# A change to a kernel

A Trainium2 kernel in raw Bass. Each change is traced through the code before it is run; then its result is given, and at the end why.

## The inputs

From the reference program:

~~~python
D_MODEL = 1024
BATCH = 1
SEQ = 256
DEPTH = 1
N_HEADS_ATTN = 8
HEAD_DIM = 64
D_ATTN = N_HEADS_ATTN * HEAD_DIM
Q_BLOCK = 128
D_SSM = D_MODEL // 2
SSM_GROUP = 16
N_SSM_GROUPS = D_SSM // SSM_GROUP
SSM_STATE = 64
DT_MIN = 1e-3
DT_MAX = 1e-1
N_EXPERT_GROUPS = 4
EXPERTS_PER_GROUP = 8
N_EXPERTS = N_EXPERT_GROUPS * EXPERTS_PER_GROUP
TOP_K = 2
D_EXPERT = D_MODEL // 4
D_IN_PROJ = 3 * D_ATTN + N_HEADS_ATTN + D_SSM + 2 * D_MODEL
EPS = 1e-6
NEG_INF = -1e30
DEPTH_2 = 2
N_MIXERS = 2
MEM_LEN = 256
MEM_HEADS = 4
MEM_WIDTH = MEM_HEADS * HEAD_DIM
MIX_WIDTH = D_MODEL - MEM_WIDTH
CONV_WIDTH = 31
MOBA_HEADS = MIX_WIDTH // HEAD_DIM
MOBA_BLOCK = 256
MOBA_TOPK = 3
Q_CHUNK = 64
N_GROUPS = 4
EXPERT_TOPK = 2
D_EXPERT_2 = 512
LN_EPS = 1e-5
DEEPNORM_ALPHA = (2 * DEPTH_2) ** 0.25
DEEPNORM_BETA = (8 * DEPTH_2) ** -0.25
N_CONV_LAYERS = (DEPTH_2 + 1) // 2
N_MOBA_LAYERS = DEPTH_2 // 2
_drawn_inputs = setup_inputs
def setup_inputs(seed=0):
    out = dict(first_inputs(seed))
    for name, value in second_inputs(seed + 1).items():
        if name != "x":
            out[name + "_2"] = value
    return out
def setup_inputs(seed=0):
    import zlib
    import numpy as np
    out = dict(_drawn_inputs(seed))
    spreads = {}
    factors = {'norm_mix_g': 3.116,
     'q_norm_g': 8.0,
     'k_norm_g': 5.363,
     'ssm_A_re': 64.0,
     'ssm_B_re': 3.074,
     'ssm_C_re': 2.871,
     'b_router_group': 12.714,
     'b_router_expert': 14.719,
     'conv_dw_b_2': 5.36,
     'conv_ln_g_2': 74.06,
     'conv_ln_b_2': 71.112,
     'b_rg_2': 7.703,
     'b_re_2': 21.683,
     'norm_ffn_g': 3.304}
    for name, (base, spread) in spreads.items():
        noise = np.random.default_rng([zlib.crc32(name.encode()), seed]).standard_normal(out[name].shape)
        drawn = base * np.exp(spread * noise) if base else spread * noise
        out[name] = __import__('jax').numpy.asarray(drawn.astype(out[name].dtype))
    for name, factor in factors.items():
        out[name] = (out[name] * factor).astype(out[name].dtype)
    return out
~~~

## The kernel

This version passes the check below. Parts that the changes do not touch are left out, as marked.

~~~python
from collections import namedtuple
from contextlib import ExitStack
import numpy as np
import concourse.bass as bass
from concourse import mybir
ALU = mybir.AluOpType
ACT = mybir.ActivationFunctionType
AX = mybir.AxisListType
F32 = mybir.dt.float32
I32 = mybir.dt.int32
P = 128
D = 1024
KD = D // P
# ... lines 14 to 16 left out
NE, NG, EPG = 32, 4, 8
NR = NG + NE
TOP_K = 2
GROUP = {"e1": 4, "e2": 2, "e3": 2}
CAPS = {e: P // x for e, x in GROUP.items()}
STEPS = {e: NE // x for e, x in GROUP.items()}
PASSES = {e: T // c - 1 for e, c in CAPS.items()}
ITEMS = {e: TOP_K * T // c for e, c in CAPS.items()}
NOVF = max(ITEMS.values())
# ... lines 26 to 38 left out
KEYS_AT, VALUES_AT = 2, 3
TAPS = 31
MIX = 768
# ... lines 42 to 68 left out
CHUNKS = [n for part in STREAM for n in part] + ["memkv"]
PLACES = ((0, 1, 2), (3, 4, 5, 0, 2, 1), (0, 1, 2, 3, 4, 5))
FIRST_LOADS = {"e1": (0, 1, 2, 3, 4, 5, 10, 11, 6, 7, 8, 9), "e2": (3, 4, 5, 0, 2, 1), "e3": (1, 2, 3, 4, 0, 5)}
def build(nc, ins, out):
    ctx = ExitStack()
    with ctx:
        _build(ctx, nc, ins, out)
def _build(ctx, nc, ins, out):
# ... lines 77 to 79 left out
    def flag(name):
        if name not in sems:
            sems[name] = ctx.enter_context(nc.semaphore(name))
        return sems[name]
# ... lines 84 to 87 left out
    x_sb = sb("x_sb", [P, TH, D])
# ... lines 89 to 95 left out
    before = sb("before", [P, P])
# ... lines 97 to 100 left out
    rows = sb("rows", [P, 2, D])
# ... lines 102 to 128 left out
    h_tok = at(0, TH, D)
# ... lines 130 to 176 left out
    xh = at(0, TH, D)
# ... lines 178 to 195 left out
    mem_tok = at(9216, TH, D)
# ... lines 197 to 223 left out
    square_junk = at(14336, D)
    qk_sq = at(13312, TH, 1024)
    tiles = {"e1": (S, Sw, SwT, xg, sg, hT, PT_buf[:, :, :, :].rearrange("p a b t -> p (a b t)"), at(8992, 256)),
             "e2": (nF[:, :].rearrange("p (a h c) -> p a h c", a=1, h=TH), at(11648, 2, TH, P), vec[:, 512:768], at(12160, 1, KD, P),
                    vec[:, 0:512], at(13184, 4, P), at(14208, D), at(13696, 512))}
    tiles["e3"] = tiles["e2"]
    rest = (tiles["e2"][6], at(13184, D))
    r_over = at(10656, NE, max(PASSES.values()))
# ... lines 232 to 234 left out
    def router_tiles(home):
        def part(off, *dims):
            a = home[:, off:off + int(np.prod(dims))]
            return a if len(dims) == 1 else a.rearrange("p (a b) -> p a b", b=dims[1])
        return RouterTiles(part(0, TH, NR), part(72, TH, NG), part(80, TH, NG),
                           *(part(88 + 8 * n, TH, NG) for n in range(4)),
                           *(part(120 + 2 * n, TH) for n in range(13)),
                           *(part(160 + 64 * n, TH, NE) for n in range(6)),
                           part(600, NE), part(640, 2 * NOVF + 2), part(680, NOVF),
                           *(part(700 + NE * n, NE) for n in range(3)),
                           *(part(800 + NOVF * NE * n, NOVF, NE) for n in range(2)),
                           *(part(1824 + NE // 2 * n, NE // 2) for n in range(2)),
                           part(544, TH, 8), part(560, TH))
    routed = {"e1": router_tiles(at(8192, 1856)), "e2": router_tiles(rows[:, :, :].rearrange("p r d -> p (r d)"))}
# ... lines 249 to 289 left out
    use2("F")
# ... lines 291 to 327 left out
    plan_moe("e2")
    before_moe["e2"] = list(uses)
    plan_turn("x3T", 4)
    for th in range(TH):
        use2("mv1", th)
    use2("qm3")
    for n in range(3):
        use2("mq", n)
    plan_attention("at3m", 4)
    for n in range(3):
        use2("mk", n)
    for th in range(TH):
        use(("mv0", th), th)
    plan_attention("at3", 12, 1)
    for n in range(4):
        use(("res3", n), (0, 1, 4, 5)[n])
    plan_moe("e3")
    before_moe["e3"] = list(uses)
    def open_bank(pe, *name):
        b, m = plan[name]
        if m:
            pe.wait_ge(bank_free[b], m)
        return b
    def close_bank(ins, *name):
        ins.then_inc(bank_full[plan[name][0]], 1)
    def full(eng, *name):
        b, m = plan[name]
        eng.wait_ge(bank_full[b], m + 1)
        return psum[:, b, :]
    def read_out(ins, *name):
        ins.then_inc(bank_free[plan[name][0]], 1)
    def evacuated(eng, *name):
        b, m = plan[name]
        eng.wait_ge(bank_free[b], m + 1)
    last_use = {"u": ("u", 1), "q": ("q", 1), "k": ("k", 1), "v": ("v", 1), "glu": ("glu", 1), "pa": ("pa", 3),
                "ps": ("ps", 3), "wo0": ("res1", 3), "wo1": ("res1", 3), "c3": ("qm2",),
                "w2o0": ("res2", 3), "w2o1": ("res2", 3), "m0": ("mq", 1), "m1": ("mk", 0), "m2": ("mk", 2),
                "m3": ("mv0", 1), "m4": ("qm3",), "w3o0": ("res3", 3), "w3o1": ("res3", 3)}
    for n in range(4):
        last_use[f"g{n}"] = ("gate", 2 * n + 1)
    for n in range(3):
        last_use[f"c{n}"] = ("conv", 2 * n + 1)
    EXTRA_SLOT = 2 * NSLOT
    ROWS_SLOT = EXTRA_SLOT + 4
    X_SLOT = ROWS_SLOT + 1
# ... lines 373 to 378 stand in the diff
    holder = [None] * NSLOT
    where, moe_loads, moe_used, moe_after = {}, {}, {}, {}
    for part, (names, width) in enumerate(zip(STREAM, (3, NSLOT, NSLOT))):
        for n, c in enumerate(names):
            s = PLACES[part][n % width]
            where[c] = (s, loads[2 * s], holder[s] or (moe_uses[2 * s], moe_uses[2 * s + 1]))
            loads[2 * s] += 1
            holder[s] = c
        e = f"e{part + 1}"
        moe_loads[e], moe_used[e], moe_after[e] = list(loads), list(moe_uses), list(holder)
        holder = [None] * NSLOT
        for s in range(ALL_SLOTS):
            if s >= ROWS_SLOT and s != UP_SLOT:
                n = 0 if part else 4
            elif part:
# ... lines 394 to 400 stand in the diff
        if isinstance(prior, str):
            full(sp, *last_use[prior])
        else:
            for half in range(2):
                if prior[half]:
                    sp.wait_ge(used[2 * s + half], prior[half] + SEED)
        sp.dma_start(ring[:, s, :], ins["stream"][CHUNKS.index(c)]).then_inc(loaded[2 * s], 16)
    def chunk(pe, c, inner):
        s, before_, _ = where[c]
        pe.wait_ge(loaded[2 * s], 16 * (before_ + 1))
        return ring[:, s, :].rearrange("p (k n) -> p k n", n=inner)
    def moe_slots(e, u):
        if e == "e1":
            return ([((6, ROWS_SLOT)[u], 1, 0), ((7, X_SLOT)[u], 1, 0)] + [((8 + n, ARENA_SLOTS[n])[u], 1, 0) for n in range(2)]
                    + [(hs, 2, u) for hs in (10, 11, 0, 1, 4, 5, 2, 3)])
        return [((2 * w, EXTRA_SLOT + 2 * w)[u], 1, 0) for w in range(2)] + [(2 * w, 2, u) for w in range(2, 6)]
    def moe_view(e, hs):
        if hs == ROWS_SLOT:
            return rows[:, :, :].rearrange("p r d -> p (r d)")
        if hs in ARENA_SLOTS:
            return at(4096 + 2048 * ARENA_SLOTS.index(hs), 2048)
        if hs == X_SLOT:
            return x_sb[:, :, :].rearrange("p h d -> p (h d)")
        return ring[:, hs // 2, (hs % 2) * 2048:(hs % 2) * 2048 + (2 if e == "e1" else 4) * 1024]
    def half_slot(e, u, w, half):
        if w == UP_AHEAD and half == 0:
            return (2 * w, UP_SLOT)[u], 1, 0
        hs, per, at_u = moe_slots(e, u)[w]
        return hs + half, per, at_u
    def last_half(e, u, w):
        hs, per, at_u = moe_slots(e, u)[w]
        return hs + (e != "e1"), per, at_u
    def half_view(hs):
        if hs == UP_SLOT:
            return at(8192, SLOT // 2)
        return ring[:, hs // 2, (hs % 2) * 2048:(hs % 2 + 1) * 2048]
    def moe_steps(e):
        return [e + n for n in (("_sel",) + (() if e == "e1" else ("_tok",)) + ("_gd", "_d21", "_split")) + (() if e == "e1" else ("_rest0", "_rest1", "_parts")) + ("_items",) + (("_tap_col",) if e == "e1" else ())]
    def normed(ln, e):
        return [ln + "_add0", ln + "_add1", ln + "_var0", e + "_tok0", ln + "_add2", ln + "_add3", ln + "_var1", e + "_tok1a"]
    milestones = {
        "vec": ["x_ms0", "h_tok0", "x_ms1", "h_tok1", "ssm_adt", "ssm_angle", "ssm_powers2", "ssm_state0",
                "ssm_state1", "qk_ms", "f_abs", "qk_tok", "logf"] + [f"ssm_state{n}" for n in range(2, 2 * NQ)] + ["y_ssm", "x1_0", "x1_1", "x1_ms0", "e1_tok0", "x1_2", "x1_3", "x1_ms1", "e1_tok1a", "e1_tok"] + moe_steps("e1")
        + ["e1_sum", "x2_0", "e1_sum1", "x2_1"] + [f"glu_in{n}" for n in range(MT - 1)] + ["conv_done", "conv_off1", "conv_off2", f"glu_in{MT - 1}"]
        + [f"conv_off{n}" for n in range(VEC_TILES + 1, MT)] + ["conv_sum", "sq_sum", "conv_var"]
        + normed("ln21", "e2") + moe_steps("e2") + ["e2_sum", "ln22_var0", "ln22_off0", "x3_0", "ln22_var1", "ln22_off1", "x3_1"] + normed("ln31", "e3") + moe_steps("e3")
# ... lines 447 to 462 left out
    def before_layer(e, name):
        return sum(per_step[name] * (STEPS[x] + (name in ahead)) for x in GROUP if x < e)
    SEED = 1
    def moe_wait(eng, e, name, value):
        eng.wait_ge(flag("moe_" + name), value + (before_layer(e, name) + SEED))
    heads_before = {"at1": 0, "at2": 8, "at3m": 12, "at3": 16}
    def attn_wait(eng, name, what, value):
        per_unit = 1 if what == "logits" else 2
        eng.wait_ge(flag("attn_" + what), per_unit * (value + heads_before[name]))
    def attention_unit(n, causal):
        return n // 2, n % 2, (P if causal and n % 2 == 0 else T)
    OVF_PE = 5
    OVF_VEC = 11
    block = ctx.enter_context(nc.Block())
    small_sem = flag("constants_loaded")
    NSMALL = 2
    @block.sync
    def _(sp):
        for th in range(TH):
            sp.dma_start(x_sb[:, th, :], ins["x"][th * P:(th + 1) * P, :]).then_inc(flag(f"x_loaded{th}"), 16)
        sp.dma_start(vec[:, :], ins["vec"]).then_inc(flag("vec_loaded"), 16)
        first = ins["stream"][CHUNKS.index("u")]
        sp.dma_start(ring[:, where["u"][0], 0:SLOT // 2], first[:, 0:SLOT // 2]).then_inc(flag("u_first_rows"), 16)
        sp.dma_start(ring[:, where["u"][0], SLOT // 2:SLOT], first[:, SLOT // 2:SLOT]).then_inc(loaded[2 * where["u"][0]], 16)
        for jj in range(4):
            r = slice(32 * jj, 32 * jj + 32)
            for c_ in range(2):
                own = ins["b_blk"][c_].rearrange("p (q j) s -> p q j s", q=NQ)[r, :, jj, :]
                sp.dma_start(b_rows[r, c_, :, :], own).then_inc(flag("b_loaded"), 16)
        sp.dma_start(wf[:, :, :], ins["wf"]).then_inc(small_sem, 16)
        sp.dma_start(brow[:, :], ins["brow"].partition_broadcast(P)).then_inc(small_sem, 16)
        sp.dma_start(gain_rows[:, :], ins["rows"][0:7, :].rearrange("r (k p) -> (r k) p", p=P)).then_inc(flag("gain_rows"), 16)
        sp.dma_start(wr[:, :, :], ins["wr"][0]).then_inc(flag("router_w1"), 16)
        for c in STREAM[0][1:]:
            load_chunk(sp, c)
        for part, e in enumerate(("e1", "e2", "e3")):
            if part == 0:
                full(sp, "y", NQ - 1)
                sp.dma_start(wr_own, ins["wr"][1]).then_inc(flag("router_w2"), 16)
            base = moe_used[e]
            X = GROUP[e]
            last = STEPS[e] // 2 - 1
            def load_group(u, step, i, more=True, freed_first=False):
                slots = moe_slots(e, u)
                if e == "e1":
                    def four_gates_behind():
                        for w in range(X):
                            hs = moe_slots(e, 1 - u)[w][0]
                            sp.wait_ge(used[hs], i + (base[hs] + u + SEED))
# ... lines 512 to 521 stand in the diff
                def gates_behind():
                    for half in range(2):
                        for w in range(2):
                            hs = moe_slots(e, 1 - u)[w][0]
                            sp.wait_ge(used[hs + half], i + (base[hs + half] + u + SEED))
                            load_half(w, hs + half, step + 1, half)
                    hs = half_slot(e, 1 - u, UP_AHEAD, 0)[0]
                    sp.wait_ge(used[hs], i + (base[hs] + u + SEED))
                    load_half(UP_AHEAD, hs, step + 1, 0)
                if more and freed_first:
                    gates_behind()
                for part_ in range(1, 3):
                    for half in range(2):
                        for w in (2 * part_, 2 * part_ + 1):
                            if (w, half) != (UP_AHEAD, 0):
                                hs, per, at_u = half_slot(e, u, w, half)
                                sp.wait_ge(used[hs], i * per + (base[hs] + at_u + SEED))
                                load_half(w, hs, step, half)
                if more and not freed_first:
                    gates_behind()
            def load_half(w, hs, step, half):
                expert = step * X + w % X
                src = ins[e + ("_gate", "_up", "_down")[w // X]][expert, :, half * 2048:(half + 1) * 2048]
                sp.dma_start(half_view(hs), src).then_inc(loaded[hs], 16)
            def load_expert(w, hs, step):
                expert = step * X + w % X
                sp.dma_start(moe_view(e, hs), ins[e + ("_gate", "_up", "_down")[w // X]][expert, :, :]).then_inc(loaded[hs], 16)
            def load_next_gates():
                for half in range(2):
                    for w in range(2):
                        hs = moe_slots(e, 1)[w][0] + half
                        if base[hs]:
                            sp.wait_ge(used[hs], base[hs] + SEED)
                        load_half(w, hs, 1, half)
            if e == "e3":
                load_next_gates()
            w_mem = ins["stream"][CHUNKS.index("memkv")].rearrange("p (k n) -> p k n", n=512)
            def load_early():
                full(sp, "at1", "pv", 3)
                load_expert(0, ROWS_SLOT, 1)
                full(sp, "memT", 3)
                sp.dma_start(w_memv, w_mem[:, :, 256:512]).then_inc(flag("mem_w_loaded"), 16)
            for n, w in enumerate(FIRST_LOADS[e]):
                if e == "e2" and n == 4:
                    sp.wait_ge(flag("conv_out"), MT)
                    load_next_gates()
# ... lines 568 to 572 left out
                if e == "e1":
                    load_expert(w, hs, 0)
# ... lines 575 to 582 left out
            if e == "e1":
                for w, hs in zip((2, 3), ARENA_SLOTS):
                    load_expert(w, hs, 1)
# ... lines 586 to 588 left out
                load_expert(1, X_SLOT, 1)
            if e == "e1":
# ... lines 591 to 595 left out
                load_group(1, STEPS[e] - 1, last, more=False)
            else:
                for n in range(1, STEPS[e]):
                    load_group(n % 2, n, n // 2, more=n < STEPS[e] - 1, freed_first=n <= 2 * ORDER_TURNS)
            if e == "e3":
                after(sp, "vec", "e3_items")
                for r in range(2):
                    sp.dma_start(rows[:, r, :], ins["rows"][7 + r:8 + r, :].partition_broadcast(P)).then_inc(flag("rows7"), 16)
            after(sp, "vec", e + "_items")
            n = sp.value_load(ovf[0:1, 2 * NOVF:2 * NOVF + 1], min_val=0, max_val=ITEMS[e])
            with sp.If(n > 0):
                with sp.Fori(0, n) as k:
                    expert = sp.value_load(ovf[0:1, bass.ds(k + NOVF, 1)], min_val=0, max_val=NE - 1)
                    for w in range(3):
                        hs, per, _ = moe_slots(e, 0)[w * X]
                        for hs_ in (hs,) if e == "e1" else (hs, hs + 1):
                            sp.wait_ge(used[hs_], moe_used[e][hs_] + STEPS[e] // 2 * per + SEED)
                        sp.wait_ge(flag(e + "_ovf_pe"), k * OVF_PE + (2, 2, 4)[w])
                        sp.dma_start(moe_view(e, hs), ins[e + ("_gate", "_up", "_down")[w]][expert, :, :]).then_inc(
                            flag(e + f"_ovf_loaded{w}"), 16)
                sp.wait_ge(flag("moe_sum_ready"), int(e[1]))
            if part < 2:
                for c in STREAM[part + 1]:
# ... lines 619 to 621 left out
        for cols, name in ((slice(0, 512), "x_final1"), (slice(512, D), "x_final")):
            after(sp, "vec", name)
            sp.dma_start(out[P:2 * P, cols], x_sb[:, 1, cols]).then_inc(flag("stored"), 16)
        sp.wait_ge(flag("stored"), 48)
    @block.gpsimd
    def _(po):
# ... lines 628 to 634 left out
        step(po.affine_select(out=ident[:, :], in_=ident[:, :], compare_op=ALU.not_equal, fill=1.0, base=0,
                              pattern=[[-1, P]], channel_multiplier=1))
# ... lines 637 to 651 left out
        step(po.affine_select(out=before[:, :], in_=before[:, :], compare_op=ALU.is_gt, fill=0.0, base=0,
                              pattern=[[1, P]], channel_multiplier=-1))
# ... lines 654 to 699 left out
        def centred_router(n):
            w = routers[n - 1]
            evacuated(po, f"e{n - 1}sums")
            step(po.tensor_scalar(wr_sums[:, 0:NR], wr_sums[:, 0:NR], -1.0 / D, None, ALU.mult))
# ... lines 704 to 720 left out
        for cols in (slice(0, PAD), slice(SPAN - STACK, SPAN)):
            step(po.memset(spans[:, :, cols], 0.0))
# ... lines 723 to 726 left out
    def _(pe):
# ... lines 728 to 748 left out
        def to_T(w, cols, name, rhs, K=KD):
            b = open_bank(pe, *name)
            for n, c in enumerate(cols):
# ... lines 752 to 763 left out
        def attention(name, heads, qT, kT, v, causal, forget=False, between=iter(()), fill=lambda n: 4):
            nbuf, buf = buffers(name)
            LAG = nbuf // 2
            for n in range(heads + LAG + 1):
                if n < heads:
                    p, th, W = attention_unit(n, causal)
                    banks = [open_bank(pe, name, "score", n, j) for j in range(2)]
                    for j, b in enumerate(banks):
                        r = slice(j * HD, (j + 1) * HD)
# ... lines 773 to 775 left out
                    if forget:
                        for j, b in enumerate(banks):
                            r = slice(j * HD, (j + 1) * HD)
# ... lines 779 to 805 left out
        def to_T_steps(w, cols, name, rhs, K=KD, at_once=1):
            b = open_bank(pe, *name)
            for n, c in enumerate(cols):
                for k in range(K):
                    last = mm(psum[:, b, n * T:(n + 1) * T], w[:, k, c * P:(c + 1) * P], rhs[:, k, :],
                              start=(k == 0), stop=(k == K - 1))
                    if (n, k) == (len(cols) - 1, K - 1):
# ... lines 813 to 822 left out
        def residual(name, chunks, lhs, e, tok):
            w = [chunk(pe, c, D) for c in chunks]
# ... lines 825 to 841 left out
        def moe(e, tok):
            S, Sw, SwT, xg, sg, hT, og, hh = tiles[e]
            F = 2 if e == "e1" else 4
            FW = F * P
            X, CAP, OV = GROUP[e], CAPS[e], OVF_VEC
            lbase = moe_loads[e]
# ... lines 848 to 899 left out
            close_bank(last, e + "count")
            b = open_bank(pe, e + "rank")
            mm(copies(b, 0, NE), before[:, :], repeated(sel[:, 0, :], NE), start=True, stop=True)
            mm(copies(b, 1, NE), ones[:, :], repeated(sel[:, 0, :], NE), start=True, stop=False)
            last = mm(copies(b, 1, NE), before[:, :], repeated(sel[:, 1, :], NE), start=False, stop=True)
            close_bank(last, e + "rank")
            if e != "e3":
                close_bank(column_sums(1), e + "sums")
            if e != "e1":
                after(pe, "vec", e + "_tok")
                residual_start(3)
            idle_products(1, {"e1": 0, "e2": 0, "e3": 2}[e])
            for b in (4, 7):
                pe.wait_ge(bank_free[b], before_moe[e][b])
            def gather(par, half):
                for k in range(4):
                    for th in range(TH):
                        last = mm(psum[:, (4, 7)[half], k * P:(k + 1) * P], tok[:, th, (4 * half + k) * P:(4 * half + k + 1) * P],
                                  S[:, par, th, :], start=(th == 0), stop=(th == TH - 1))
                last.then_inc(flag(("moe_gathA", "moe_gathB")[half]), 1)
            def gather_parts(par, half):
                if e == "e1":
                    return gather(par, half)
                after(pe, "vec", e + "_parts")
                for k in range(4):
                    cols = slice((4 * half + k) * P, (4 * half + k + 1) * P)
                    for n in range(3):
                        for th in range(TH):
                            last = mm(psum[:, (4, 7)[half], k * P:(k + 1) * P], parts[n][th][:, cols], S_half[:, par, th, :],
                                      start=(n == 0 and th == 0), stop=(n == 2 and th == TH - 1))
                last.then_inc(flag(("moe_gathA", "moe_gathB")[half]), 1)
            moe_wait(pe, e, "S", 1)
            gather(0, 0)
            gather(0, 1)
            after(pe, "vec", e + "_split")
            for b in (5, 6):
                pe.wait_ge(bank_free[b], before_moe[e][b])
            def memory_keys():
                wait_T("memT")
                pe.wait_ge(flag("mem_w_loaded"), 2 * 16)
                to_T(w_memk, (0, 1), ("memk",), memT)
            def memory_values():
                b = open_bank(pe, "memv")
                for th in range(TH):
                    for k in range(KD):
# ... lines 945 to 951 stand in the diff
                views = [moe_view(e, s[0]) for s in slots]
                if e != "e1":
                    chosen = pe.value_load(split[0:1, 0, bass.ds(i * 2 + u, 1)], min_val=0, max_val=SLOT)
                    up_chosen = pe.value_load(split[0:1, 1, bass.ds(i * 2 + u, 1)], min_val=0, max_val=6 * SLOT) if u else chosen
# ... lines 956 to 963 stand in the diff
                    memory_values()
                moe_wait(pe, e, "xgA", c(1))
                for g in range(2):
                    if keys and g == 0:
                        evacuated(pe, "memk")
                    if values and g == 1:
                        evacuated(pe, "memv")
                    if g == 0:
                        moe_wait(pe, e, "hT", c(0))
                    else:
                        moe_wait(pe, e, "SwT", c(0))
                    for x in range(X):
                        arrived(X * g + x)
                    wv = [views[X * g + x].rearrange("p (k n) -> p k n", k=KD) for x in range(X)]
                    for k in range(KD):
                        if g == 0 and k == 4:
                            moe_wait(pe, e, "xgB", c(1))
                        if e != "e1" and k == 4:
                            for x in range(X):
                                arrived(X * g + x, 1)
                        for n in blocks:
                            r = slice(n * BLOCK, (n + 1) * BLOCK)
                            if e == "e1":
                                w = wv[n][:, k, :]
                            elif n:
                                w = half_view(half_slot(e, u, X * g + (n == 1), k // 4)[0])[:, k % 4 * FW:(k % 4 + 1) * FW]
                            else:
                                w = ring_flat[:, bass.ds((up_chosen if g and k < 4 else chosen) + (first_at[g] + k * FW), FW)]
                            last = mm(psum[r, 5 + g, 0:FW], xg[:, u % PICKED[e], k, r], w, start=(k == 0), stop=(k == KD - 1))
                            if e == "e1" and k == KD - 1:
                                last.then_inc(used[slots[X * g + n][0]], 1)
                            elif e != "e1" and k % 4 == 3 and n in (1, 3):
                                last.then_inc(used[half_slot(e, u, X * g + (n == 1), k // 4)[0]], 1)
                moe_wait(pe, e, "S", c(4, 2))
                moe_wait(pe, e, "outA", c(0))
                gather_parts(1 - u, 0)
                moe_wait(pe, e, "h", c(1))
                for f in range(F):
                    last = pe.transpose(psum[:, 5, f * P:(f + 1) * P], hh[:, f * P:(f + 1) * P], ident[:, :])
                last.then_inc(flag("moe_T"), 1)
                moe_wait(pe, e, "outB", c(0))
                gather_parts(1 - u, 1)
                for th in range(TH):
                    last = pe.transpose(psum[:, 6, th * P:(th + 1) * P], Sw[:, u, th, :], ident[:, :])
                last.then_inc(flag("moe_Sw"), 1)
                moe_wait(pe, e, "hT", c(1))
# ... lines 1010 to 1016 stand in the diff
                    elif half == 0:
                        for x in range(X):
                            arrived(2 * X + x, 1)
                    for f in fs:
                        for n in blocks:
                            r = slice(n * BLOCK, (n + 1) * BLOCK)
                            if e == "e1":
                                w = wv[n][:, f, half * 512:(half + 1) * 512]
                            elif n:
                                w = wv[n == 1][:, f, half * 512:(half + 1) * 512]
# ... lines 1027 to 1033 stand in the diff
                        last.then_inc(flag("moe_down"), 1)
                moe_wait(pe, e, "SwT", c(1))
                moe_wait(pe, e, "outA", c(1))
                for th in range(TH):
                    for half in range(2):
                        if half and th == 0:
                            moe_wait(pe, e, "outB", c(1))
                        last = mm(psum[:, 2 * th + half, :], SwT[:, th * P:(th + 1) * P], og[:, half * 512:(half + 1) * 512],
                                  start=False, stop=False, skip_group_check=True)
                        if half == 0:
                            last.then_inc(flag("moe_scattered_bank"), 1)
# ... lines 1045 to 1051 stand in the diff
                        step_(u, i)
            moe_wait(pe, e, "xgA", STEPS[e] + 1)
            moe_wait(pe, e, "xgB", STEPS[e] + 1)
            ovp, ovv = flag(e + "_ovf_pe"), flag(e + "_ovf_vec")
            after(pe, "vec", e + "_items")
            n = pe.value_load(ovf[0:1, 2 * NOVF:2 * NOVF + 1], min_val=0, max_val=ITEMS[e])
            with pe.If(n > 0):
                with pe.Fori(0, n) as k_:
                    pe.wait_ge(ovv, k_ * OV + 4)
                    for half, b in enumerate((4, 7)):
                        for k in range(4):
                            for th in range(TH):
                                mm(psum[:, b, k * P:(k + 1) * P], tok[:, th, (4 * half + k) * P:(4 * half + k + 1) * P],
                                   S[:, 0, th, :], start=(th == 0), stop=(th == TH - 1))
                    for th in range(TH):
                        last = pe.transpose(psum[:, 6, th * P:(th + 1) * P], Sw[:, 0, th, :], ident[:, :])
                    last.then_inc(ovp, 1)
                    pe.wait_ge(ovv, k_ * OV + 7)
                    for g in range(2):
                        pe.wait_ge(flag(e + f"_ovf_loaded{g}"), k_ * 16 + 16)
                        wv = moe_view(e, moe_slots(e, 0)[X * g][0]).rearrange("p (k n) -> p k n", k=KD)
                        for k in range(KD):
                            last = mm(psum[:, 5 + g, 0:FW], xg[:, 0, k, :], wv[:, k, :], start=(k == 0), stop=(k == KD - 1))
                    last.then_inc(ovp, 1)
                    pe.wait_ge(ovv, k_ * OV + 8)
                    for f in range(F):
                        last = pe.transpose(psum[:, 5, f * P:(f + 1) * P], hh[:, f * P:(f + 1) * P], ident[:, :])
                    last.then_inc(ovp, 1)
                    pe.wait_ge(ovv, k_ * OV + 9)
                    pe.wait_ge(flag(e + "_ovf_loaded2"), k_ * 16 + 16)
                    wv = moe_view(e, moe_slots(e, 0)[2 * X][0]).rearrange("p (k n) -> p k n", n=D)
                    for half, b in enumerate((4, 7)):
                        for f in range(F):
                            last = mm(psum[:, b, :], hT[:, f, :], wv[:, f, half * 512:(half + 1) * 512], start=(f == 0), stop=(f == F - 1))
                    last.then_inc(ovp, 1)
                    pe.wait_ge(ovv, k_ * OV + OV)
                    for half in range(2):
                        for th in range(TH):
                            last = mm(psum[:, 2 * th + half, :], SwT[:, th * P:(th + 1) * P], og[:, half * 512:(half + 1) * 512],
                                      start=False, stop=False, skip_group_check=True)
                    last.then_inc(ovp, 1)
                    pe.wait_ge(ovp, k_ * OVF_PE + 2 * OVF_PE)
            moe_wait(pe, e, "scattered", STEPS[e])
            pe.sem_inc(flag("moe_sum_ready"), 1)
            if e == "e2":
# ... lines 1097 to 1116 left out
        def ssm_in(q):
            for jj in range(4):
                open_bank(pe, "bu", q, 2 + jj)
            for c_ in range(2):
                for jj in range(4):
                    r = slice(32 * jj, 32 * jj + 32)
# ... lines 1123 to 1174 left out
        b = open_bank(pe, "F")
        for th in range(TH):
            last = pe.transpose(psum[:, b, 8 * th:8 * th + 8], f_sum[:, th * P:(th + 1) * P], ident[0:8, 0:8])
        close_bank(last, "F")
# ... lines 1179 to 1194 left out
        def glu_and_ssm():
# ... lines 1196 to 1201 left out
            for n in range(4):
                yield from to_T_steps(chunk(pe, "ps", D), (2 * n, 2 * n + 1), ("ps", n), y_ssm, 4, 2)
# ... lines 1204 to 1212 left out
        w = chunk(pe, "pa", D)
# ... lines 1214 to 1247 left out
        w2o = [chunk(pe, c, D) for c in ("w2o0", "w2o1")]
# ... lines 1249 to 1316 left out
        def values_and_outputs():
# ... lines 1318 to 1327 left out
            w3o.extend(chunk(pe, c, D) for c in ("w3o0", "w3o1"))
# ... lines 1329 to 1339 left out
        def values(s, h):
# ... lines 1341 to 1344 left out
        attention("at3", 12, qT3, lambda p: kT3[:, p, :], values, True,
# ... lines 1346 to 1357 left out
    def _(ac):
# ... lines 1359 to 1390 left out
        def moe(e):
            S, Sw, SwT, xg, sg, hT, og, hh = tiles[e]
            r = routed[e]
            F = 2 if e == "e1" else 4
            FW = F * P
            X = GROUP[e]
# ... lines 1397 to 1413 left out
            if e == "e1":
                ac.dma_start(wr[:, :, :], ins["wr"][2]).then_inc(flag("router_w3"), 16)
# ... lines 1416 to 1420 left out
            def step_(u, i):
                def c(k, per=1):
                    return i * (2 * per) + (u * per + k)
                hs, per, at_u = last_half(e, u, X - 1)
                ac.wait_ge(used[hs], i * per + (moe_used[e][hs] + at_u + 1 + SEED))
                act(sg[:, 0:FW], psum[:, 5, 0:FW], ACT.Silu).then_inc(flag("moe_silu"), 1)
                moe_wait(ac, e, "gathA", c(2))
                gathered(1 - u)
                moe_wait(ac, e, "T", c(1))
                act(hT[:, 0:F, :], psum[:, 5, 0:FW].rearrange("p (f c) -> p f c", f=F), ACT.Copy).then_inc(flag("moe_hT"), 1)
                moe_wait(ac, e, "down", c(1))
                act(og[:, 0:512], psum[:, 4, :], ACT.Copy).then_inc(flag("moe_outA"), 1)
            if e == "e1":
                for n in range(STEPS[e]):
                    if n == KEYS_AT:
                        src = full(ac, "memk")
                        copy_out(("memk",), mem_k[:, :, :], src.rearrange("p (a t) -> p a t", a=2))
                    step_(n % 2, n // 2)
            else:
                with ac.Fori(0, STEPS[e] // 2) as i:
                    for u in range(2):
                        step_(u, i)
# ... lines 1443 to 1457 left out
        def take_T(name, which=(1, 3)):
# ... lines 1459 to 1485 left out
        step(act(f_e, f_abs, ACT.Exp, scale=-1.0))
        step(act(f_l, f_e, ACT.Ln, bias=1.0))
# ... lines 1488 to 1499 left out
        src = full(ac, "F")
        copy_out(("F",), Ft, src[:, 0:16].rearrange("p (a h) -> p a h", a=2))
# ... lines 1502 to 1528 left out
        ac.dma_start(gain, ins["rows"][0:1, :].partition_broadcast(P)).then_inc(flag("gain_loaded"), 16)
        ac.dma_start(mem_tok, ins["mem"].rearrange("(h p) d -> p h d", p=P)).then_inc(flag("mem_loaded"), 16)
        for th in range(TH):
# ... lines 1532 to 1539 left out
            step(act(rms_r[:, th:th + 1], rms_r[:, th:th + 1], ACT.Sqrt, scale=1.0 / D))
# ... lines 1541 to 1544 left out
        def load_rows(a):
            for r in range(2):
                ac.dma_start(rows[:, r, :], ins["rows"][a + r:a + r + 1, :].partition_broadcast(P)).then_inc(flag(f"rows{a}"), 16)
        after(ac, "vec", "e1_sum")
        for th in range(TH):
            if th:
                after(ac, "vec", "e1_sum1")
            step(act(x_sb[:, th, 512:D], psum[:, 2 * th + 1, :], ACT.Copy))
# ... lines 1553 to 1574 left out
        for n in range(1, MT):
            after(ac, "vec", f"conv_off{n}")
            cols = slice(n if n > 1 else 0, n + 1)
            act(sq[:, cols, :], conv[:, cols, :], ACT.Square).then_inc(flag("conv_sq"), 1)
        after(ac, "vec", "conv_var")
        step(act(rstd, rstd, ACT.Sqrt, bias=eps))
# ... lines 1581 to 1584 left out
        def layer_norm(name, e=None):
            for th in range(TH):
# ... lines 1587 to 1593 left out
                if name == "ln22":
                    after(ac, "vec", f"ln22_off{th}")
                    step(act(x_sb[:, th, 512:D], psum[:, 2 * th + 1, :], ACT.Identity, bias=ln_off[:, th:th + 1], scale=ln_r[:, th:th + 1]))
# ... lines 1597 to 1624 left out
        moe_wait(ac, "e3", "scattered_bank", 2 * STEPS["e3"])
        junk_at = lambda hf: at(512 * hf, 512)
        step(act(junk_at(0), psum[:, 2, :], ACT.Identity, scale=-1.0 / D, accum_out=tail_s[:, 0:1]))
# ... lines 1628 to 1630 left out
        moe_wait(ac, "e3", "scattered", STEPS["e3"])
        step(act(junk_at(1), psum[:, 3, :], ACT.Identity, scale=-1.0 / D, accum_out=tail_s[:, 1:2]))
# ... lines 1633 to 1637 left out
        step(act(ln_r[:, 1:2], tail_s[:, 5:6], ACT.Sqrt, scale=1.0 / D, bias=tail_s[:, 7:8]))
        finish(ac, "act", "ln32_std1")
    @block.vector
    def _(ve):
# ... lines 1642 to 1726 left out
        def centred(a, th, cols):
            xh_ = x_sb[:, th, cols]
            step(stt(out=xh_, in0=xh_, scalar=bn2[:, th, 0:1], in1=rows[:, 0, cols], op0=ALU.subtract, op1=ALU.mult))
        def shifted(th, cols):
            xh_ = x_sb[:, th, cols]
            step(stt(out=xh_, in0=xh_, scalar=ln_r[:, th:th + 1], in1=rows[:, 1, cols], op0=ALU.mult, op1=ALU.add))
        whole, halves = slice(0, D), (slice(0, D // 2), slice(D // 2, D))
        def residual_norm(name, ln, a, e):
            for th in range(TH):
# ... lines 1736 to 1752 left out
                else:
                    for cols in halves:
                        centred(a, th, cols)
# ... lines 1756 to 1758 left out
        def residual_rms():
            for th in range(TH):
# ... lines 1761 to 1765 left out
                step(ts(r_, half_ms[:, 2 * th:2 * th + 1], half_ms[:, 2 * th + 1:2 * th + 2], 1e-6 * D, ALU.add, ALU.add))
# ... lines 1767 to 1771 left out
                for cols, name_ in zip(halves, ("_tok1a", "_tok") if th else (None, "_tok0")):
                    step(stt(out=xh[:, th, cols], in0=x_sb[:, th, cols], scalar=r_, in1=gain[:, cols], op0=ALU.mult, op1=ALU.mult))
                    if name_:
                        tell("e1" + name_)
        def sum_ready(e):
            moe_wait(ve, e, "scattered0", STEPS[e])
            tell(e + "_sum")
        def rest_ready(e):
            moe_wait(ve, e, "scattered", STEPS[e])
# ... lines 1781 to 1799 left out
        def moe(e):
            S, Sw, SwT, xg, sg, hT, og, hh = tiles[e]
            r = routed[e]
            F = 2 if e == "e1" else 4
            FW = F * P
            X, CAP, OV, EXTRA = GROUP[e], CAPS[e], OVF_VEC, PASSES[e]
            last = STEPS[e] // 2 - 1
# ... lines 1807 to 1956 left out
            def step_(u, n, i, first=False):
                places(1 - u, n + 1)
                shares_of(1 - u, n + 1)
                if first and e != "e1":
                    thirds()
                hs, per, at_u = last_half(e, u, 2 * X - 1)
                ve.wait_ge(used[hs], i * per + (moe_used[e][hs] + at_u + 1 + SEED))
                moe_wait(ve, e, "silu", n + 1)
                tt(hh[:, 0:FW], sg[:, 0:FW], psum[:, 6, 0:FW], ALU.mult).then_inc(flag("moe_h"), 1)
                moe_wait(ve, e, "gathB", n + 2)
                gathered(1 - u)
                moe_wait(ve, e, "Sw", n + 1)
                ve.tensor_copy(SwT[:, :], psum[:, 6, 0:T]).then_inc(flag("moe_SwT"), 1)
                hs, per, at_u = last_half(e, u, 3 * X - 1)
                ve.wait_ge(used[hs], i * per + (moe_used[e][hs] + at_u + 1 + SEED))
                ve.tensor_copy(og[:, 512:1024], psum[:, 7, :]).then_inc(flag("moe_outB"), 1)
            step_(0, 0, 0, first=True)
# ... lines 1974 to 2001 left out
            if e == "e1":
# ... lines 2003 to 2010 left out
                for n in range(1, STEPS[e]):
                    if n == VALUES_AT:
                        src = full(ve, "memv")
                        read_out(ve.tensor_copy(mem_v[:, :, :], src.rearrange("p (a t) -> p a t", a=2)), "memv")
                    step_(n % 2, n, n // 2)
            else:
                with ve.Fori(0, last) as i:
                    step_(1, i * 2 + 1, i)
                    step_(0, i * 2 + 2, i + 1)
                step_(1, STEPS[e] - 1, last)
            ovp, ovv = flag(e + "_ovf_pe"), flag(e + "_ovf_vec")
            n = ve.value_load(ovf[0:1, 2 * NOVF:2 * NOVF + 1], min_val=0, max_val=ITEMS[e])
            with ve.If(n > 0):
                moe_wait(ve, e, "scattered", STEPS[e])
                with ve.Fori(0, n) as k_:
# ... lines 2026 to 2042 left out
                    ve.tensor_copy(hT[:, 0:F, :], psum[:, 5, 0:FW].rearrange("p (f c) -> p f c", f=F)).then_inc(ovv, 1)
# ... lines 2044 to 2047 left out
        for th in range(TH):
            r_ = rms_r[:, th:th + 1]
            after(ve, "act", f"x_sq{th}")
            step(ts(r_, rms_ms[:, th:th + 1], 1.0 / D, 1e-6, ALU.mult, ALU.add))
# ... lines 2052 to 2066 left out
        step(stt(out=sc(7), in0=sc(6), scalar=-TWO_PI_HI, in1=s_th, op0=ALU.mult, op1=ALU.add))
        step(stt(out=sc(7), in0=sc(6), scalar=-TWO_PI_LO, in1=sc(7), op0=ALU.mult, op1=ALU.add))
        step(ts(sc(5), sc(7), SIN_MAX, -SIN_MAX, ALU.min, ALU.max))
        step(stt(out=sc(6), in0=sc(5), scalar=-1.0, in1=sc(5), op0=ALU.mult, op1=ALU.min))
# ... lines 2071 to 2100 left out
        for c_ in range(2):
# ... lines 2102 to 2106 left out
            for o in range(2):
                r = slice(o * HD, (o + 1) * HD)
# ... lines 2109 to 2126 left out
        def ssm_states(q, between=lambda: None):
            js = slice(4 * q, 4 * q + 4)
# ... lines 2129 to 2183 left out
        step(stt(out=f_abs, in0=f_raw, scalar=-1.0, in1=f_raw, op0=ALU.mult, op1=ALU.max))
# ... lines 2185 to 2192 left out
        step(stt(out=f_log, in0=f_raw, scalar=0.0, in1=f_l, op0=ALU.min, op1=ALU.subtract))
# ... lines 2194 to 2201 left out
        evacuated(ve, "F")
# ... lines 2203 to 2372 left out
        moe_wait(ve, "e3", "scattered_bank", 2 * STEPS["e3"] - 1)
# ... lines 2374 to 2377 left out
        for th in range(TH):
            if th:
                after(ve, "act", "ln32_squares1")
            for hf, cols in enumerate(halves):
                mean, op = (tail_s[:, 2:3], ALU.add) if th else (bn2[:, 0, 0:1], ALU.subtract)
                step(stt(out=x_sb[:, th, cols], in0=psum[:, 2 * th + hf, :], scalar=mean, in1=rows[:, 0, cols], op0=op, op1=ALU.mult))
# ... lines 2384 to 2387 left out
            else:
                for cols, name in zip(halves, ("x_final1", "x_final")):
                    shifted(th, cols)
# ... lines 2391 to 2406 left out
def _layout(a):
    w_in = a["w_in"][0]
    chunks = {"u": _tiles(w_in, 1544, 2056), "q": _tiles(w_in, 0, 512), "k": _tiles(w_in, 512, 1024),
              "v": _tiles(w_in, 1024, 1536), "glu": _tiles(a["w_glu"][0], 0, 512),
              "pa": _tiles(a["w_proj_attn"][0], 0, D), "ps": _tiles(a["w_proj_ssm"][0], 0, D),
# ... lines 2412 to 2414 left out
    for name, w in (("wo", a["w_out"][0]), ("w2o", a["w_o_2"][0]), ("w3o", a["w_o_2"][1])):
        for n in range(2):
            chunks[f"{name}{n}"] = _tiles(w[512 * n:512 * (n + 1)], 0, D)
    cw = a["conv_w_in_2"][0]
    for n in range(3):
        cols = [cw[:, c + P * (2 * n + m):c + P * (2 * n + m + 1)] for m in range(2) for c in (0, MIX)]
        chunks[f"c{n}"] = _tiles(np.concatenate(cols, 1), 0, 512)
# ... lines 2422 to 2457 left out
    for e, (g, u, d) in (("e1", (a["w_expert_gate"][0], a["w_expert_up"][0], a["w_expert_down"][0])),
                         ("e2", tuple(a[n][0].reshape(NE, *a[n].shape[3:]) for n in ("w_gate_2", "w_up_2", "w_down_2"))),
                         ("e3", tuple(a[n][1].reshape(NE, *a[n].shape[3:]) for n in ("w_gate_2", "w_up_2", "w_down_2")))):
        out[e + "_gate"], out[e + "_up"], out[e + "_down"] = _experts(g), _experts(u), _experts(d)
    return {n: np.ascontiguousarray(v) for n, v in out.items()}
def kernel(**inputs):
# ... lines 2464 to 2468 left out
    out = nc.dram_tensor("out_x", (T, D), F32, kind="ExternalOutput").ap()
    build(nc, named, out)
    r = _run(nc, [{f"in_{n}": v for n, v in arrays.items()}], core_ids=[0])
    return r.results[0]["out_x"].reshape(1, T, D)
~~~

## The check

Each version is built for the chip and then run in the instruction-level simulator with its race detector on. The run must end, and the outputs must be finite and agree with the reference within bounds. A version can fail by a data race, a semaphore race, a deadlock, NaN or inf, wrong values, a read of memory that it has not written, or a refusal by the build. The simulator fills memory that was never written with NaN and refuses most reads of bytes that still belong to an earlier tile.

## Change 1, to the kernel above

~~~diff
--- before.py
+++ after.py
@@ -373,6 +373,7 @@
     ARENA_SLOTS = (X_SLOT + 1, X_SLOT + 2)
     UP_SLOT = ARENA_SLOTS[-1] + 1
     ALL_SLOTS = UP_SLOT + 1
+    E1_DOWN_SLOTS = (2, 3, 4, 5)
     loaded = [flag(f"loaded{s}") for s in range(ALL_SLOTS)]
     used = [flag(f"used{s}") for s in range(ALL_SLOTS)]
     loads, moe_uses = [0] * ALL_SLOTS, [0] * ALL_SLOTS
@@ -394,7 +395,7 @@
                 n = 8 if s // 2 in (0, 1, EXTRA_SLOT // 2, EXTRA_SLOT // 2 + 1) or s in (2 * UP_AHEAD, UP_SLOT) else 16
             else:
                 n = 4 if s in (6, 7, 8, 9) else 8 * (s < EXTRA_SLOT)
-            loads[s] += n
+            loads[s] += n + (part == 0 and s in E1_DOWN_SLOTS)
             moe_uses[s] += n
     def load_chunk(sp, c):
         s, _, prior = where[c]
@@ -512,10 +513,17 @@
                             load_expert(w, hs, step + 1)
                     if more and freed_first:
                         four_gates_behind()
+                    final = not more
                     for w, (hs, per, at_u) in enumerate(slots):
                         if w >= X:
                             sp.wait_ge(used[hs], i * per + (base[hs] + at_u + SEED))
-                            load_expert(w, hs, step)
+                            if not (final and w >= 2 * X):
+                                load_expert(w, hs, step)
+                    if final:
+                        for f in range(2):
+                            for w in range(2 * X, 3 * X):
+                                hs, cols = slots[w][0], slice(f * D, (f + 1) * D)
+                                sp.dma_start(moe_view(e, hs)[:, cols], ins[e + "_down"][step * X + w % X, :, cols]).then_inc(loaded[hs], 16)
                     if more and not freed_first:
                         four_gates_behind()
                     return
@@ -945,7 +953,7 @@
                         last = mm(psum[:, b, th * 256:(th + 1) * 256], memT[:, k, th * P:(th + 1) * P], w_memv[:, k, :],
                                   start=(k == 0), stop=(k == KD - 1))
                 close_bank(last, "memv")
-            def step_(u, i, keys=False, values=False):
+            def step_(u, i, keys=False, values=False, final=False):
                 def c(k, per=1):
                     return i * (2 * per) + (u * per + k)
                 slots = moe_slots(e, u)
@@ -956,8 +964,12 @@
                     first_at = (NSLOT * SLOT if u else 0, 2 * SLOT)
                 blocks = (0, 1, 2, 3) if e == "e1" else (0, 2, 3, 1)
                 def arrived(w, half=0):
-                    hs, per, at_u = slots[w] if e == "e1" else half_slot(e, u, w, half)
-                    pe.wait_ge(loaded[hs], i * (16 * per) + 16 * (lbase[hs] + at_u + 1))
+                    if e == "e1":
+                        hs, per, at_u = slots[w]
+                        pe.wait_ge(loaded[hs], i * (16 * per) + 16 * (lbase[hs] + at_u + 1 + half))
+                    else:
+                        hs, per, at_u = half_slot(e, u, w, half)
+                        pe.wait_ge(loaded[hs], i * (16 * per) + 16 * (lbase[hs] + at_u + 1))
                 if keys:
                     memory_keys()
                 if values:
@@ -1010,7 +1022,7 @@
                 for x in range(X):
                     arrived(2 * X + x)
                 wv = [views[2 * X + x].rearrange("p (k n) -> p k n", n=D) for x in range(X)]
-                for fs, half in ([(range(F), 0), (range(F), 1)] if e == "e1" else
+                for fs, half in ([((0,), 0), ((0,), 1), ((1,), 0), ((1,), 1)] if final else [(range(F), 0), (range(F), 1)] if e == "e1" else
                                  [((0, 1), 0), ((0, 1), 1), ((2, 3), 0), ((2, 3), 1)]):
                     if 0 in fs:
                         moe_wait(pe, e, ("xgA", "xgB")[half], c(2))
@@ -1027,7 +1039,7 @@
                             else:
                                 w = ring_flat[:, bass.ds(chosen + (4 * SLOT + f * D + half * 512), 512)]
                             last = mm(psum[r, (4, 7)[half], :], hT[:, f, r], w, start=(f == 0), stop=(f == F - 1))
-                            if half and f == fs[-1] and (e == "e1" or n in (1, 3)):
+                            if half and f == fs[-1] and (f == F - 1 if e == "e1" else n in (1, 3)):
                                 hs = slots[2 * X + (n if e == "e1" else n == 1)][0]
                                 last.then_inc(used[hs + (f == 3)], 1)
                     if half == 0 and F - 1 in fs:
@@ -1045,7 +1057,7 @@
                     last.then_inc(flag(("moe_scattered0", "moe_scattered")[th]), 1)
             if e == "e1":
                 for n in range(STEPS[e]):
-                    step_(n % 2, n // 2, n == KEYS_AT, n == VALUES_AT)
+                    step_(n % 2, n // 2, n == KEYS_AT, n == VALUES_AT, n == STEPS[e] - 1)
             else:
                 with pe.Fori(0, STEPS[e] // 2) as i:
                     for u in range(2):
~~~

### Trace

1. Hunks in order.
 - `E1_DOWN_SLOTS = (2, 3, 4, 5)`: new Python constant.
 - `loads[s] += n + (part == 0 and s in E1_DOWN_SLOTS)`: raises the expected load counts of ring half slots 2 to 5 after part 0; `moe_uses` keeps `n`.
 - `load_group`, e1 branch: when `more` is false, the four down loads become eight DMAs, each of 1024 columns, all on `loaded[hs]`.
 - PE `step_` gains `final`.
 - `arrived`: for e1 the threshold gains `16 * half`.
 - Down loop: in the final step the order is f=0 into both banks 4 and 7, then f=1 into both.
 - `used[...]` increment for e1 now needs `f == F - 1`.
 - The e1 call passes `n == STEPS[e] - 1`.

2. Slots. For e1, X = 4 and STEPS = 8. The shared list is `(10, 11, 0, 1, 4, 5, 2, 3)`, so w = 4..7 (up) take 10, 11, 0, 1 and w = 8..11 (down) take 4, 5, 2, 3. The set {2,3,4,5} matches the constant. Each has per = 2 and at_u = u.

3. Load totals. Slots 2 to 5 get n = 8 in part 0 (one load per step), and `True` adds one, giving 9. The DMAs agree: steps 0 to 6 give 7, and step 7 gives two. `moe_loads["e1"]` is a copy taken before this addition, so `lbase` is unshifted. The later `where[c]` and `moe_loads["e2"]` are read from the raised list, so `chunk` and e2 thresholds move by 16 for these slots. The overflow branch uses `_ovf_loaded{w}`, not `loaded`. The totals close.

4. Are the two pieces the right bytes? `moe_view("e1", hs)` has 2048 columns. f = 0 copies 0:1024, f = 1 copies 1024:2048, with the same slice of `e1_down` for expert 7*4 + w % 4. PE views them as `"p (k n) -> p k n", n=D`, so piece f is exactly `wv[n][:, f, :]`. Source and destination both have 128 partitions. Both operands are a DRAM source and an SBUF destination, which a DMA may use.

5. Can SP overwrite a slot still in use, or skip one? In the final group the loop still executes `sp.wait_ge(used[hs], i * per + (base[hs] + at_u + SEED))` for all w >= 4; with i = 3, u = 1 that is base + 7 + SEED, the end of step 6. Up loads are issued within that loop, and the down pieces only after all the waits. PE step 6 needs nothing from step 7's loads, so no cycle arises.

6. Down loop by hand. Ordinary e1 step: `(range(2), 0)`, `(range(2), 1)`. The last f is 1 = F - 1, so each block n increments `used` once, on half 1. Final step: `((0,), 0)`, `((0,), 1)`, `((1,), 0)`, `((1,), 1)`. On `((0,), 1)`, f = 0 is not F - 1, so there is no early increment; on `((1,), 1)` each slot gets its one increment. The total of 8 uses per slot stands. `moe_down` follows `half == 0 and F - 1 in fs`, which is true only for `((1,), 0)`, so it rises once, after bank 4 is complete.

7. Is an accumulation damaged by alternating banks? Banks 4 and 7 each get start at f = 0 and stop at f = 1 for each 32-partition block. The Trainium skill (PSUM page) says a first matmul clears bits only in its own bank and written quadrants. f = 0 in bank 7 therefore leaves bank 4's bits set, and blocks are separate quadrants. ScalarE reads bank 4 after `down` while PE writes bank 7, a different bank. VectorE waits for `used[3]`, whose final increment is on bank 7's n = 3 block; that is the last product there. `xgA` and `xgB` are waited in the two passes with 0 in `fs`. These points close.

8. Does PE wait for the second piece? For `((1,), 0)` the `if 0 in fs` fails and `elif half == 0` runs `arrived(2 * X + x, 1)`. The threshold is i*32 + 16*(lbase + 1 + 1 + 1) = 96 + 16*(lbase + 3) = 16*(lbase + 9). `((1,), 1)` follows on the same queue, so piece 1 is covered. In ordinary steps both entries contain 0, so that branch never runs.

9. Does the first wait prove the first piece landed? Before the downs `arrived(2 * X + x)` waits for `loaded[hs] >= 96 + 16*(lbase + 2)` = 16*(lbase + 8). With lbase = L, the semaphore stands at 16*(L + 7) after step 6. SP then issues for slot 4 piece 0 (+16) and, three DMAs later, piece 1 (+16), with no wait between the two. Both are in flight on `loaded[4]`. The DMA page of the Trainium skill states that a DMA's 16 increments come from up to 16 engines that finish independently, and that with two in-flight DMAs sharing one semaphore the lower threshold can pass on the second's early completions while the first has not fully landed. An example: 12 engines finish piece 0 and 4 of those engines also finish piece 1, giving 16*(L + 7) + 16. PE passes and reads `wv[n][:, 0, :]` with four engines' partitions of piece 0 missing.

10. Does something else order them? Issue on one SP queue is not completion order; the skill says completion is not FIFO per issuing engine. No `used` wait or other semaphore stands between piece 0 and piece 1. PE is the only waiter, and its threshold lies in the middle of the pair. The same holds for slots 5, 2 and 3.

11. Do neighbouring loads share this shape? Ordinary refills of `loaded[hs]` come after a `used[hs]` wait, and PE made that use after the prior load's wait, so a single DMA is outstanding. For chunk `u`, the first half goes to the separate flag `u_first_rows` and the second to `loaded`. `rows7`, issued as two DMAs, has its waiter in left-out lines. The new pair is a different case: two DMAs outstanding with an intermediate threshold that is waited on.

12. Weighing. Counts, slots, columns, banks and releases balance, so no hang follows from arithmetic. The remaining fault is the intermediate wait of 16*(L + 8) on `loaded[2..5]`, which increments of either of two unordered DMAs can meet. Its presence does not depend on the schedule of PE: SP always issues both with nothing between. Stale reads of piece 0 are the possible consequence, but the semaphore ambiguity is structural and should be reported first, on those slots in e1's final step.

Verdict before the run: it fails with a semaphore race (chance of passing: 9 in 100).

### Result

The version failed with a semaphore race.

~~~text
SemaphoreRace: PE (I-3486) waits for semaphore $120 loaded4 >= 192, which can be met by SP (I-324) (incremented it to 192) and also by SP (I-328) (incremented it to 208): on hardware the wait may pass after either.
~~~

## Trying a fix

Step 9 found this: PE's `loaded4 >= 192` is `16 * (lbase[4] + 8)` with `lbase[4]` = 4; SP's two pieces bring 192 and 208. Slots 5, 2 and 3 match. First pieces need their own flag, waited in full, so `loaded` again gains one load per step.

~~~diff
--- before.py
+++ after.py
@@ -374,5 +374,4 @@
     UP_SLOT = ARENA_SLOTS[-1] + 1
     ALL_SLOTS = UP_SLOT + 1
-    E1_DOWN_SLOTS = (2, 3, 4, 5)
     loaded = [flag(f"loaded{s}") for s in range(ALL_SLOTS)]
     used = [flag(f"used{s}") for s in range(ALL_SLOTS)]
@@ -396,5 +395,5 @@
             else:
                 n = 4 if s in (6, 7, 8, 9) else 8 * (s < EXTRA_SLOT)
-            loads[s] += n + (part == 0 and s in E1_DOWN_SLOTS)
+            loads[s] += n
             moe_uses[s] += n
     def load_chunk(sp, c):
@@ -524,5 +523,6 @@
                             for w in range(2 * X, 3 * X):
                                 hs, cols = slots[w][0], slice(f * D, (f + 1) * D)
-                                sp.dma_start(moe_view(e, hs)[:, cols], ins[e + "_down"][step * X + w % X, :, cols]).then_inc(loaded[hs], 16)
+                                sp.dma_start(moe_view(e, hs)[:, cols], ins[e + "_down"][step * X + w % X, :, cols]).then_inc(
+                                    loaded[hs] if f else flag("e1_down_first"), 16)
                     if more and not freed_first:
                         four_gates_behind()
@@ -967,5 +967,5 @@
                     if e == "e1":
                         hs, per, at_u = slots[w]
-                        pe.wait_ge(loaded[hs], i * (16 * per) + 16 * (lbase[hs] + at_u + 1 + half))
+                        pe.wait_ge(loaded[hs], i * (16 * per) + 16 * (lbase[hs] + at_u + 1))
                     else:
                         hs, per, at_u = half_slot(e, u, w, half)
@@ -1020,6 +1020,9 @@
                 last.then_inc(flag("moe_Sw"), 1)
                 moe_wait(pe, e, "hT", c(1))
-                for x in range(X):
-                    arrived(2 * X + x)
+                if final:
+                    pe.wait_ge(flag("e1_down_first"), X * 16)
+                else:
+                    for x in range(X):
+                        arrived(2 * X + x)
                 wv = [views[2 * X + x].rearrange("p (k n) -> p k n", n=D) for x in range(X)]
                 for fs, half in ([((0,), 0), ((0,), 1), ((1,), 0), ((1,), 1)] if final else [(range(F), 0), (range(F), 1)] if e == "e1" else
~~~

The new flag receives exactly four DMAs, 64 in all, and PE waits for all 64 before the f = 0 products. Each `loaded` of slots 2 to 5 then has one outstanding DMA, waited for before f = 1. Its total is 8 again, so the later thresholds return to their old values once the extra load is dropped. One more semaphore is used, and left-out lines could hide a limit; the swapped bank order was not yet fully exercised. Both risks look small. Chance of passing: 92 in 100.

The patched version passed the check.

The run confirms that the patched version builds and passes, though it was not run on a chip. The patch cures the fault: 64 is the new flag's full count, and PE already waited for four first pieces before the f = 0 products, so no order is added and the split stays. "Its total is 8 again" is e1's share; slot 4 stands at 12 loads after e1. No run tested the swapped bank order alone.

## Why change 1 failed

The Trainium skill's DMA page gives the deciding rule: while two DMAs in flight share a semaphore, a value below their common total does not prove that either has landed.

Before the change each down slot took a single DMA per step, its refills issued behind a `used[hs]` wait, and PE waited for its full count.

A chip would likely be harmed too: the page reports stale partitions observed on trn2 in this pattern.

The trace in hindsight. Step 9 decided it, and step 10 excluded any other ordering. One count in step 9 is false: "three DMAs later, piece 1". The f = 0 pieces of w = 8 to 11 come first, so slot 4's piece 1 is the fourth DMA after its piece 0, with three between; I-324 and I-328 agree. The message names slot 4 alone; slots 5, 2 and 3 run the same code. The `rows7` remark in step 11 rested on left-out lines. The patched version keeps the split down loop of steps 6 and 7, and it passed the check.

To carry over. When one load is split into two DMAs so that a consumer can start on the first piece, check whether both pieces increment one semaphore while the consumer waits for the middle value, with nothing that orders the second piece's increments after that wait or after all of the first piece's; a correct total does not make that wait safe.
